# A change to a kernel

A Trainium2 kernel in Tile. Each change is traced through the code before it is run; then its result is given, and at the end why.

## The inputs

From the reference program:

~~~python
D_MODEL = 1024
BATCH = 1
SEQ = 512
DEPTH = 2
N_A_LAYERS = DEPTH // 2
N_B_LAYERS = DEPTH - N_A_LAYERS
D_FF = 2816
RWKV_HEAD = 64
RWKV_HEADS = D_MODEL // RWKV_HEAD
LORA_DECAY = 64
LORA_AAA = 64
LORA_GATE = 160
RWKV_LN_EPS = 64e-5
N_SHIFT_MIX = 6
DIFF_HEAD = 64
DIFF_HEADS = D_MODEL // (2 * DIFF_HEAD)
DIFF_V_HEAD = 2 * DIFF_HEAD
Q_BLOCK = 128
NORM_EPS = 1e-6
SUBLN_EPS = 1e-5
DEPTH_2 = 1
GRID_W = 64
CTX_LEN = 256
MLA_HEADS = 8
MLA_NOPE = 64
MLA_ROPE = 32
MLA_V = 64
Q_LORA = 256
KV_LORA = 128
MLA_WIDTH = MLA_HEADS * MLA_V
NA_HEADS = 8
NA_DIM = 64
NA_KR = 8
NA_KC = 16
NA_WIDTH = NA_HEADS * NA_DIM
ROPE_THETA = 10000.0
EPS = 1e-6
KV_SPLITS = (KV_LORA, MLA_ROPE, NA_WIDTH, NA_WIDTH)
Q_SPLITS = (Q_LORA, MLA_WIDTH, NA_WIDTH, NA_WIDTH, D_MODEL, D_MODEL)
KV_COLS = KV_LORA + MLA_ROPE + 2 * NA_WIDTH
IN_WIDTH = KV_COLS + Q_LORA + MLA_WIDTH + 2 * NA_WIDTH + 2 * D_MODEL
_drawn_inputs = setup_inputs
def setup_inputs(seed=0):
    out = dict(first_inputs(seed))
    for name, value in second_inputs(seed + 1).items():
        if name != "x":
            out[name + "_2"] = value
    return out
def setup_inputs(seed=0):
    import zlib
    import numpy as np
    out = dict(_drawn_inputs(seed))
    spreads = {}
    factors = {'ffn_norm': 3.217,
     'mix_norm': 4.511,
     'rwkv_w1': 8.0,
     'rwkv_w2': 8.0,
     'rwkv_a0': 4.823,
     'rwkv_k_k': 64.0,
     'rwkv_k_a': 8.0,
     'rwkv_ln_g': 53.89,
     'rwkv_ln_b': 50.595,
     'kv_norm': 6.767,
     'k_norm': 8.0,
     'diff_q_norm': 8.0,
     'diff_subln': 64.0,
     'ctx_2': 7.004,
     'c_ctx_2': 2.956,
     'b_mod_2': 8.0,
     'norm_g_2': 8.0,
     'g_cq_2': 8.0,
     'w_uq_2': 6.849,
     'g_ckv_2': 8.0,
     'rpb_2': 64.0}
    for name, (base, spread) in spreads.items():
        noise = np.random.default_rng([zlib.crc32(name.encode()), seed]).standard_normal(out[name].shape)
        drawn = base * np.exp(spread * noise) if base else spread * noise
        out[name] = __import__('jax').numpy.asarray(drawn.astype(out[name].dtype))
    for name, factor in factors.items():
        out[name] = (out[name] * factor).astype(out[name].dtype)
    return out
~~~

## The kernel

This version passes the check below. Parts that the changes do not touch are left out, as marked.

~~~python
import math
from contextlib import ExitStack, contextmanager
import numpy as np
import concourse.bass as bass
import concourse.tile as tile
from concourse import mybir
F32 = mybir.dt.float32
F32R = mybir.dt.float32r
I32 = mybir.dt.int32
AF = mybir.ActivationFunctionType
ALU = mybir.AluOpType
AX = mybir.AxisListType
PSUM = bass.MemoryType.PSUM
DRAM = bass.MemoryType.DRAM
P = 128
T = 512
C = 1024
NK = 8
# ... lines 19 to 25 stand in the diff
EPS2 = 1e-6
VEC1024 = [
    "ffn_norm00", "ffn_norm01", "ffn_norm10", "ffn_norm11", "mix0", "mix1",
    "mu0", "mu1", "mu2", "mu3", "mu4", "mu5",
    "a0", "k_k", "k_a", "r_k", "ln_g", "ln_b", "kv_norm",
    "norm_g2", "final_g", "c2", "cc2", "bm0", "bm1", "bm2",
# ... lines 32 to 34 left out
def fm(v):
    return np.ascontiguousarray(np.asarray(v).reshape(-1, P).T)
# ... lines 37 to 43 left out
def pack(inp):
    a = {k: np.asarray(v) for k, v in inp.items()}
    o = {}
    o["xT"] = np.ascontiguousarray(a["x"][0].T.reshape(NK, P, T).transpose(1, 0, 2))
# ... lines 48 to 58 left out
    for i in range(3):
        vecs[f"bm{i}"] = a["b_mod_2"][0, i * C:(i + 1) * C]
# ... lines 61 to 71 left out
    kp = lambda w: np.ascontiguousarray(w.reshape(NK, P, -1).transpose(1, 0, 2).reshape(P, -1))
# ... lines 73 to 76 left out
    o["w_kvk"] = pack_rhs(a["w_kv"][:, :C])
    o["w_kvv"] = pack_rhs(a["w_kv"][:, C:])
# ... lines 79 to 97 left out
    o["w_mod"] = np.ascontiguousarray(a["w_mod_2"][0].reshape(NK, P, 3, C).transpose(2, 0, 1, 3))
    o["ctxT"] = np.ascontiguousarray(a["ctx_2"][0].T.reshape(NK, P, 256).transpose(1, 0, 2))
    o["rpbT"] = rpb_layout(a["rpb_2"][0])
    g = a["g_cq_2"][0]
    o["vec2"] = np.stack([two(a["k_norm"]), two(a["diff_q_norm"][0]), a["diff_subln"][0],
# ... lines 103 to 108 left out
def pack_rhs(w):
    k, m = w.shape
    return np.ascontiguousarray(w.reshape(k // P, P, m // T, T).transpose(2, 1, 0, 3).reshape(m // T, P, -1))
def rpb_layout(rpb):
# ... lines 113 to 117 left out
    for b in range(4):
# ... lines 119 to 124 left out
        out.append(np.where(ok[None], rpb[:, ro, co], np.float32(NEG)))
# ... lines 126 to 161 left out
class K:
    def __init__(self, tc, es, I):
        self.tc, self.nc, self.I = tc, tc.nc, I
# ... lines 165 to 168 left out
        self.hp = pool("hp", 16)
        self.wp = pool("wp", 3)
        self.st = pool("st", 2)
        self.sm = pool("sm", 4)
        self.dr = pool("dr", 1, space=DRAM)
# ... lines 174 to 187 left out
        self.vec2 = self.cp.tile([P, 6], F32, name="vec2")
        nc.scalar.dma_start(self.vec2, I["vec2"])
    @contextmanager
    def phase(self, name, banks=None):
        self.banks = banks or {"A": 2, "B": 3, "C": 3}
        with self.tc.tile_pool(name=name, bufs=1, reuse_waits="tile") as u:
            with self.tc.tile_pool(name=name + "ps", bufs=1, space=PSUM, reuse_waits="tile") as self.ps:
                yield u
# ... lines 196 to 198 left out
    def unit(self, tag, bufs, dt=F32, w=T):
        self.n += 1
        return self.u.tile([P, w], dt, tag=tag, name=f"{tag}{self.n}", bufs=bufs)
    def hunit(self, dt=F32):
        self.n += 1
        return self.hp.tile([P, T], dt, tag="h", name=f"hl{self.n}")
    def bank(self, tag, name="ps"):
        self.n += 1
        return self.ps.tile([P, T], F32, tag=tag, name=f"{name}{self.n}", bufs=self.banks[tag])
    def stage(self, dt=F32, tag="gn", w=T):
        self.n += 1
        return self.st.tile([P, w], dt, tag=tag, name=f"{tag}{self.n}",
                            bufs={"gn": 3, "h": 2, "sq": 2, "sqa": 1, "R": 1}[tag])
    def small(self, w, tag, bufs=2, dt=F32):
        self.n += 1
        return self.sm.tile([P, w], dt, tag=tag, name=f"{tag}{self.n}", bufs=bufs)
    def tiny(self, w, tag, bufs=2, dt=F32):
        self.n += 1
        return self.u.tile([P, w], dt, tag=tag, name=f"{tag}{self.n}", bufs=bufs)
    def wraw(self, src, n):
        self.n += 1
        raw = self.wp.tile([P, 1024], F32, tag="raw", name=f"raw{self.n}", bufs=3)
        self.nc.sync.dma_start(raw[:, :n * P], src)
        return raw
    def wload(self, src, n, own=False):
        nc = self.nc
        w = n * P
        raw = self.wraw(src, n)
        pool, bufs, tag = (self.u, 1, "own") if own else (self.wp, 3, "w")
        hi = pool.tile([P, 1024], F32R, tag=tag + "hi", name=f"whi{self.n}", bufs=bufs)
        lo = pool.tile([P, 1024], F32R, tag=tag + "lo", name=f"wlo{self.n}", bufs=bufs)
# ... lines 230 to 237 left out
    def proj(self, out, src, hl):
        for _ in self.proj_steps(out, src, hl):
            pass
# ... lines 241 to 259 left out
    def rsqrt(self, x, w, eps, mul, tag="rq", op=None):
        nc = self.nc
        fam = "rq" if tag == "rtok" else tag
        sm = self.small if tag == "rtok" else self.tiny
        a, y, t = (sm(w, f"{fam}_{n}", bufs=1) for n in "ayt")
        z = self.small(w, tag) if tag == "rtok" else self.tiny(w, tag, bufs=1 if tag == "kn_r" else 2)
# ... lines 266 to 269 left out
        s = sm(w, f"{fam}_s", bufs=1, dt=I32)
# ... lines 271 to 277 left out
    def rstd_tok(self, acc, n, eps):
        nc = self.nc
        ps = self.bank("A", "ssp")
        for b in range(4):
            nc.tensor.matmul(ps[:, b:b + 1], acc[:, b * P:(b + 1) * P], self.ones[:, 0:1], start=True, stop=True)
        return self.rsqrt(ps[:, 0:4], 4, eps, 1.0 / n, tag="rtok")
    def bcast(self, r, nb, bank="A"):
        nc = self.nc
        pr = self.bank(bank, "rbp")
        d = self.stage(tag="sq")
        d3 = d[:, 0:nb * P].rearrange("p (b t) -> p b t", b=nb)
        nc.vector.tensor_copy(d3, r.rearrange("p (b o) -> p b o", o=1).broadcast_to([P, nb, P]))
        for b in range(nb):
            nc.tensor.transpose(pr[:, b * P:(b + 1) * P], d[:, b * P:(b + 1) * P], self.ident)
        R = self.stage(tag="R")
        nc.scalar.copy(R[:, 0:nb * P], pr[:, 0:nb * P])
# ... lines 294 to 296 left out
    def ffn(self, pre, l, s, nxt, perm=False):
        nc = self.nc
        x = self.x
        hl = pre.hl
        with self.phase("ffn") as self.u:
            R = pre.R()
            hh = []
            mod = self.modulation() if (l, s) == (0, 0) else iter(())
            for j in range(NF):
                pg, pu = self.bank("B", "pg"), self.bank("C", "pu")
                self.proj(pg, self.I[f"wi{l}{s}"][j, 0], hl)
                self.proj(pu, self.I[f"wi{l}{s}"][j, 1], hl)
                gn = self.stage()
                nc.vector.tensor_tensor(gn, pg, R, op=ALU.mult)
                nc.scalar.activation(gn, gn, AF.Silu)
                nc.gpsimd.tensor_tensor(gn, gn, R, op=ALU.mult)
                h = self.stage(tag="h")
                nc.vector.tensor_tensor(h, pu, gn, op=ALU.mult)
                next(mod, None)
# ... lines 316 to 322 stand in the diff
                    t = self.stage(tag="h")
                    nc.vector.scalar_tensor_tensor(t, po, 0.5, x[c], op0=ALU.mult, op1=ALU.add)
                    nc.scalar.copy(x[c].rearrange("p (c r) -> p c r", r=8), t.rearrange("p (r c) -> p c r", r=8))
                else:
                    nc.vector.scalar_tensor_tensor(x[c], po, 0.5, x[c], op0=ALU.mult, op1=ALU.add)
                if nxt is not None:
                    nxt.add(c)
    def tok_proj(self, src, hl, tags, use):
        mm = self.nc.tensor.matmul
        ws = [self.wload(src[:, c * 1024:(c + 1) * 1024], 8, c == 3) for c in range(4)]
        for i in range(len(tags)):
            o = self.bank(tags[i], "ptk")
            for k in range(NK):
                xh, xl = hl[k](i)
                s = slice((k % 2) * T, (k % 2) * T + T)
# ... lines 338 to 340 left out
                mm(o, xl, wh, start=False, stop=k == NK - 1)
            use(i, o)
    def head_norm_tok(self, src, hl, rtok, gain, out, tag, ttag="C"):
# ... lines 344 to 346 left out
        def use(i, o):
            t = self.unit("hn", 4)
            nc.scalar.activation(t, o, AF.Copy, scale=rtok[:, i:i + 1])
            sq = self.stage(tag="sq")
            nc.gpsimd.tensor_tensor(sq, t, t, op=ALU.mult)
            nc.vector.tensor_reduce(ss[:, i * 8:i * 8 + 8], sq.rearrange("p (h d) -> p h d", h=8), axis=AX.X, op=ALU.add)
            ts.append(t)
# ... lines 354 to 366 left out
    def shared_kv(self, pre, nxt):
        nc, I = self.nc, self.I
        self.kd = self.dr.tile([NK, P, T], F32, name="kd")
        self.vd = self.dr.tile([P, 4, C], F32, name="vd")
        hl = self.tok_slices(pre.hl)
        with self.phase("kv") as self.u:
            rtok = pre.rtok()
            pre.R()
            for q in range(2):
                def out(m, pt):
                    k = self.unit("kn", 3)
                    nc.scalar.activation(k, pt, AF.Copy, scale=self.vec2[:, 0:1])
                    nc.sync.dma_start(self.kd[4 * q + m], k)
                self.head_norm_tok(I["w_kvk"][q], hl, rtok, None, out, "B")
            for q in range(2):
                def use(i, o):
                    v = self.unit("vn", 3)
                    nc.scalar.activation(v, o, AF.Copy, scale=rtok[:, i:i + 1])
                    nc.sync.dma_start(self.vd[:, i, q * T:(q + 1) * T], v)
                self.tok_proj(I["w_kvv"][q], hl, "BBBB", use)
            for k in range(NK):
                nxt.add(k)
    def mix(self, h, i, k):
        nc = self.nc
        t = self.stage()
        nc.scalar.activation(t, h[k], AF.Copy, scale=self.omu[:, i * 8 + k:i * 8 + k + 1])
        nc.vector.scalar_tensor_tensor(t[:, 1:], h[k][:, :T - 1], self.v(f"mu{i}", k), t[:, 1:], op0=ALU.mult, op1=ALU.add)
        return t
    def time_mix(self, pre, nxt):
        nc, I = self.nc, self.I
        mm = nc.tensor.matmul
        ck = lambda t: t.rearrange("p (c t) -> p c t", t=64)
        mb = lambda mask, n: mask.rearrange("p (o t) -> p o t", o=1).broadcast_to([P, n, 64])
        HR = [slice(0, 64), slice(64, 128)]
        dram = lambda n, s: self.dr.tile(s, F32, name=n)
        xs, bvd, bond = dram("xs", [P, NK, T]), dram("bvd", [NK, P, T]), dram("bond", [NK, P, T])
        Xd = [dram(f"Xd{g}", [8, P, 8, 4, 64]) for g in range(2)]
        ABd = [dram(f"ABd{g}", [2, 4, 2, 8, 32, 32]) for g in range(2)]
# ... lines 405 to 413 stand in the diff
            lw = lambda src, p=P: self.load(self.unit("lw", 3), src, p)
            hun = self.hunit
            R = pre.R()
            c0 = VCOL["mu0"]
            self.omu = self.tiny(48, "omu", bufs=1)
            nc.vector.tensor_scalar(self.omu, self.vec[:, c0:c0 + 48], -1.0, 1.0, op0=ALU.mult, op1=ALU.add)
# ... lines 420 to 432 stand in the diff
            nc.scalar.activation(th[0:64], pw[0:64, :], AF.Tanh)
            nc.vector.memset(th[64:65], 1.0)
            nc.scalar.copy(ta[0:64], pa[0:64, :])
            G = [dict() for _ in range(2)]
            def xunit():
                self.n += 1
                return self.xp.tile([P, T], F32, tag="x", name=f"xu{self.n}")
            def yn():
                self.n += 1
                return self.u.tile([P, 4, T], F32, tag="YN", name=f"YN{self.n}", bufs=2)
            def pre1(g):
                D = G[g]
                gs = slice(g * T, (g + 1) * T)
# ... lines 446 to 448 left out
                for b in range(4):
                    pu = self.bank("A", "pu")
# ... lines 451 to 453 left out
                D["A"] = []
                for m in range(4):
                    pm = self.bank("A", "pm")
                    mm(pm, a2[0:64, m * P:(m + 1) * P], ta[0:64, :], start=True, stop=True)
                    D["A"].append(hun())
                    nc.scalar.activation(D["A"][m], pm, AF.Sigmoid, bias=self.v("a0", 4 * g + m))
                    yield 860
                D["E"], D["Ei"], D["fs"], D["e0"] = [], [], self.tiny(32, "fs"), self.tiny(32, "e0", bufs=1)
                fs, e0 = ck8(D["fs"]), ck8(D["e0"])
                for m in range(4):
                    pd = self.bank("A", "pd")
                    for b in range(4):
                        mm(pd[:, b * P:(b + 1) * P], sig[b][:, m * P:(m + 1) * P], self.tri, start=True, stop=True)
                    e, ei = xunit(), xunit()
                    nc.scalar.activation(e, pd, AF.Exp)
                    nc.scalar.activation(ei, pd, AF.Exp, scale=-1.0)
                    nc.vector.tensor_tensor(fs[:, m, 0:7], ck(e)[:, 0:7, 63], ck(ei)[:, 1:8, 31], op=ALU.mult)
                    nc.vector.tensor_copy(e0[:, m, :], ck(e)[:, :, 31])
                    nc.vector.memset(ck(e)[:, :, 31], 1.0)
                    nc.vector.memset(ck(ei)[:, :, 31], 1.0)
                    D["E"].append(e)
                    D["Ei"].append(ei)
                    yield 860
            ck8 = lambda t: t.rearrange("p (m c) -> p m c", c=8)
            def kout(g, i, src):
                pk = [self.bank("A", "pk") for _ in range(4)]
                G[g]["p%d" % i] = pk
                for c in range(4):
                    wh, wl = self.wload(src[g][:, c * 1024:(c + 1) * 1024], 8)
                    for j in range(2):
                        k = 2 * c + j
                        hi, lo = self.split(self.mix(h, i, k), self.unit("mx", 4, F32R), self.unit("mx", 4, F32R))
                        for m in range(4):
                            s = slice(j * T + m * P, j * T + (m + 1) * P)
                            self.mm3(pk[m], wh[:, s], wl[:, s], hi, lo, k == 0, k == 7)
                            yield 640
            def kdone(g):
                D = G[g]
                ssb = self.bank("D", "ssb")
                kk, km = [], []
                for m in range(4):
                    v, pk = 4 * g + m, D["p1"][m]
                    sq = self.stage(tag="sq")
                    nc.scalar.activation(sq, pk, AF.Square, scale=self.v("k_k", v))
                    t = self.stage(tag="h")
                    nc.scalar.activation(t, D["A"][m], AF.Identity, scale=self.v("k_a", v), bias=oka[:, v:v + 1])
                    kk.append(f("kk"))
                    nc.scalar.activation(kk[m], pk, AF.Copy, scale=self.v("k_k", v))
                    km.append(hun())
                    nc.vector.tensor_tensor(km[m], pk, t, op=ALU.mult)
                    headsums(ssb, m, sq)
                    yield 860
                D["kr"] = self.rsqrt(ssb[:, 0:32], 32, 1e-24, None, tag="kn_r", op=ALU.max)
                D["at"], D["bt"], D["kt"], D["km"], D["U"] = kk, [], [], km, []
# ... lines 508 to 511 left out
            def headbc(r, m):
                L = self.stage(tag="sq")
                lb = r.rearrange("p (b m h) -> p b m h", b=4, m=4)[:, :, m, :]
                nc.vector.tensor_copy(L.rearrange("p (b h d) -> p b h d", b=4, h=2),
                                      lb.rearrange("p b (h o) -> p b h o", o=1).broadcast_to([P, 4, 2, 64]))
                pr = self.bank("D", "pr")
                for b in range(4):
                    nc.tensor.transpose(pr[:, b * P:(b + 1) * P], L[:, b * P:(b + 1) * P], self.ident)
                return pr
            def knorm(g):
# ... lines 522 to 529 stand in the diff
                    nc.gpsimd.tensor_tensor(t, D["A"][m], Ei, op=ALU.mult)
                    bt = f("bt")
                    nc.vector.scalar_tensor_tensor(bt, kk[m], -1.0, t, op0=ALU.mult, op1=ALU.mult)
# ... lines 533 to 538 stand in the diff
                    D["kt"].append(kt)
                    self.spill(Xd[g], XAT, m, kk[m])
                    pab = small16(lambda o, c, hd: mm(o, bt[HR[hd], c], kk[m][HR[hd], c], start=True, stop=True))
                    U = Ut[:, m, :]
                    nc.vector.tensor_tensor(ck(U), ck(pab), mb(self.mS, 8), op=ALU.mult)
                    D["U"].append(U)
                    for b in range(2):
                        for hd in range(2):
                            q = 64 * hd + 32 * b
                            nc.sync.dma_start(ABd[g][b, m, hd].rearrange("c s t -> s c t"), ck(U)[q:q + 32, :, 32 * b:32 * b + 32])
# ... lines 549 to 561 left out
            def masked(lt, rt, mask, out):
                p = small16(lambda o, c, hd: mm(o, lt[HR[hd], c], rt[HR[hd], c], start=True, stop=True))
                nc.vector.tensor_tensor(ck(out), ck(p), mb(mask, 8), op=ALU.mult)
# ... lines 565 to 569 left out
            def subst(g):
                self.n += 1
                AL = self.wp.tile([P, 1024], F32, tag="raw", name=f"AL{g}", bufs=3)
                nc.sync.dma_start(AL, ABd[g].rearrange("b m h c s t -> (b m h c) (s t)"))
                A3 = AL.rearrange("p (s t) -> p s t", s=32)
                nc.vector.memset(AL[:, 0:1024:33], 1.0)
                for t in range(1, 32):
                    for i0 in range(0, t, 16):
                        n = min(16, t - i0)
                        w = t - i0
                        tmp = self.stage(tag="h")
                        tv = tmp[:, 0:n * w].rearrange("p (i s) -> p i s", i=n)
                        col = A3[:, i0:t, t].rearrange("p (o s) -> p o s", o=1).broadcast_to([P, n, w])
                        nc.vector.tensor_tensor(tv, A3[:, i0:i0 + n, i0:t], col, op=ALU.mult)
                        nc.vector.tensor_reduce(A3[:, i0:i0 + n, t], tv, axis=AX.X, op=ALU.add)
                    if t % 8 == 7:
                        yield 4000
                nc.sync.dma_start(WLd[g].rearrange("b m h c s t -> (b m h c) (s t)"), AL)
            def rdone(g):
                D = G[g]
                D["rt"] = []
                for m in range(4):
                    v, pr = 4 * g + m, D["p0"][m]
                    rt = f("rt")
                    nc.vector.tensor_tensor(rt, pr, D["E"][m], op=ALU.mult)
                    rk = self.stage(tag="sq")
                    nc.vector.scalar_tensor_tensor(rk, pr, self.v("r_k", v), D["km"][m], op0=ALU.mult, op1=ALU.mult)
                    D["rt"].append(rt)
                    self.spill(Xd[g], XRT, m, rt)
                    pb = self.bank("D", "pb")
                    mm(pb, self.bones, rk, start=True, stop=True)
                    bon = tr()
                    nc.scalar.copy(bon, pb)
                    nc.sync.dma_start(bond[v], bon)
                    yield 860
            def prepb(g):
                D = G[g]
                for m in range(4):
                    self.spill(Xd[g], XBH, m, tokens(D["bt"][m], ident2, tr()))
                    yield 1350
                    self.spill(Xd[g], XRB, m, masked(D["bt"][m], D["rt"][m], self.mI, tr()))
                    yield 1350
            def merge(g):
                D = G[g]
                for m in range(4):
                    U = D["U"][m]
                    for b in range(2):
                        for hd in range(2):
                            q = 64 * hd + 32 * b
                            nc.sync.dma_start(ck(U)[q:q + 32, :, 32 * b:32 * b + 32], WLd[g][b, m, hd].rearrange("c s t -> s c t"))
                    WT = self.stage(tag="h")
# ... lines 621 to 626 left out
                    YT = self.stage(tag="sq")
# ... lines 628 to 636 left out
                    for hd in range(2):
                        q = 64 * hd
                        nc.vector.tensor_copy(ck(U)[q:q + 32, :, 32:64], pw_[q:q + 32, 0:256].rearrange("p (c t) -> p c t", t=32))
                    self.spill(Xd[g], XW, m, U)
                    yield 900
            def vdone(g):
                G[g]["vt"] = []
                for m in range(4):
                    vt = f("vt")
                    nc.scalar.copy(vt, G[g]["p2"][m])
                    G[g]["vt"].append(vt)
                yield 0
            def prepc(g, ms):
                D = G[g]
                for m in ms:
                    vt = D["vt"][m]
                    bv = tr()
                    self.load(bv, bond[4 * g + m])
                    nc.gpsimd.tensor_tensor(bv, bv, vt, op=ALU.mult)
                    nc.sync.dma_start(bvd[4 * g + m], bv)
                    V = tokens(vt, cent2, tr())
                    yield 1350
                    at, kt, rt = D["at"][m], D["kt"][m], D["rt"][m]
                    pr_ = lambda l, r: (lambda o, c, hd: mm(o, l[HR[hd], c], r[HR[hd], c], start=True, stop=True))
                    t = masked(kt, at, self.mS, tr())
                    yield 1350
                    self.spill(Xd[g], XP, m, prod(t, V, tr()))
                    yield 1350
                    t = tokens(kt, ident2, tr())
                    yield 1350
                    self.spill(Xd[g], XKV, m, prod(t, V, tr()))
                    yield 1350
                    t = masked(kt, rt, self.mI, tr())
                    yield 1350
                    self.spill(Xd[g], XY, m, prod(V, t, tr()))
                    yield 1350
            cs = lambda name: self.tiny(256, "cs", bufs=5)
            m4 = lambda t: t.rearrange("p (m t) -> p m t", m=4)
            def chain(g):
                D = G[g]
# ... lines 677 to 679 left out
                for c in range(8):
                    self.n += 1
                    ld = self.u.tile([P, 8, 4, 64], F32, tag="ld", name=f"ld{self.n}", bufs=2)
# ... lines 683 to 691 left out
                    else:
                        pu = self.bank("C", "pu")
# ... lines 694 to 698 left out
                    psa = self.bank("C", "psa")
# ... lines 700 to 705 left out
                    if c < 7:
                        pss = self.bank("C", "pss")
# ... lines 708 to 726 left out
            def gnorm(g):
                YN = G[g]["YN"]
                ps = self.bank("D", "pv2")
                for m in range(4):
                    sq = self.stage(tag="sq")
                    nc.scalar.activation(sq, YN[:, m, :], AF.Square)
                    headsums(ps, m, sq)
                    yield 430
                r = self.rsqrt(ps[:, 0:32], 32, 64e-5, 1.0 / 64, tag="kn_r")
                for m in range(4):
                    nc.vector.tensor_tensor(YN[:, m, :], YN[:, m, :], headbc(r, m), op=ALU.mult)
                    yield 860
            def glora():
                g1 = [lw(I["g1"][:, q * 480:min(1280, (q + 1) * 480)]) for q in range(3)]
                p0, p1 = self.bank("A", "pg0"), self.bank("A", "pg1")
                for m in range(NK):
                    xg = self.mix(h, 5, m)
                    gw = g1[m // 3][:, (m % 3) * 160:(m % 3) * 160 + 160]
                    mm(p0, gw[:, 0:128], xg, start=m == 0, stop=m == 7)
                    yield 860
                    mm(p1[0:32, :], gw[:, 128:160], xg, start=m == 0, stop=m == 7)
                    yield 860
                self.gs = self.unit("th", 2), self.unit("th", 2)
                nc.scalar.activation(self.gs[0], p0, AF.Sigmoid)
                nc.scalar.activation(self.gs[1][0:32], p1[0:32, :], AF.Sigmoid)
            def final(g):
                D = G[g]
                gs = slice(g * T, (g + 1) * T)
                g2a, g2b = lw(I["g2"][0:128, gs]), lw(I["g2"][128:160, gs], 32)
                D["z"] = []
                for m in range(4):
                    v, ms = 4 * g + m, slice(m * P, (m + 1) * P)
                    pm = self.bank("A", "pm")
                    mm(pm, g2a[:, ms], self.gs[0], start=True, stop=False)
                    yield 860
                    mm(pm, g2b[0:32, ms], self.gs[1][0:32, :], start=False, stop=True)
                    bv = self.load(tr(), bvd[v])
                    z = self.stage()
                    nc.vector.scalar_tensor_tensor(z, D["YN"][:, m, :], self.v("ln_g", v), bv, op0=ALU.mult, op1=ALU.add)
                    nc.vector.scalar_tensor_tensor(z, z, self.v("ln_b", v), pm, op0=ALU.add, op1=ALU.mult)
                    D["z"].append(self.split(z, self.unit("f", 16, F32R), self.unit("f", 16, F32R)))
                    yield 860
            def out_part(g):
                for m in range(NK):
                    if g == 0:
                        self.x[m] = self.load(xunit(), xs[:, m, :])
                    po = self.bank("A", "po")
                    yield from self.proj_steps(po, I["w_o"][g, m], G[g]["z"])
                    nc.vector.tensor_tensor(self.x[m], self.x[m], po, op=ALU.add)
# ... lines 776 to 792 stand in the diff
        while n > 0:
            c = next(g, None)
            if c is None:
                return
            yield c
            n -= c
    def between(self, lead, *streams):
        fill = self.zipped(*streams)
        debt = 0
        for want in lead:
            debt += want
            while debt > 0:
                c = next(fill, None)
                if c is None:
                    break
                debt -= c
        for _ in fill:
            pass
    def zip(self, *streams):
        for _ in self.zipped(*streams):
            pass
    def zipped(self, *streams):
        st = [[0.0, i, [iter(g) for g in s]] for i, s in enumerate(streams)]
        while st:
            s = min(st)
            while s[2]:
                try:
                    c = next(s[2][0])
                    s[0] += c
                    yield c
                    break
                except StopIteration:
                    s[2].pop(0)
            if not s[2]:
                st.remove(s)
# ... lines 828 to 832 left out
    def diff_attn(self, pre, nxt):
        nc, I = self.nc, self.I
# ... lines 835 to 837 left out
        hl = self.tok_slices(pre.hl)
        with self.phase("diff") as self.u:
            rtok = pre.rtok()
            dist, lam = self.unit("dist", 1), self.unit("lam", 1, w=400)
# ... lines 842 to 852 left out
            nc.vector.tensor_scalar(sub, self.vec2[:, 2:3], 1.0 - li, None, op0=ALU.mult)
            gq = self.tiny(8, "gq", bufs=1)
            for hd in range(8):
                nc.vector.tensor_scalar(gq[:, hd:hd + 1], self.vec2[:, 1:2], 2.0 ** (hd - 2), None, op0=ALU.mult)
            qs, oh = [], []
            def project(q):
                def out(m, pt):
                    t = self.unit("q", 6)
                    nc.scalar.activation(t, pt, AF.Copy, scale=gq[:, 4 * q + m:4 * q + m + 1])
                    qs.append(t)
                self.head_norm_tok(I["w_q"][q], hl, rtok, None, out, "AB"[q == 0], "AC"[q == 0])
            def attend(hd):
                kt, vt = self.unit("kt", 2), self.unit("vt", 2)
# ... lines 866 to 868 left out
                o = self.unit("o", 3)
                po = self.bank("B", "po")
                so, rc4 = self.tiny(4, "so"), self.tiny(4, "rc4")
                for i in range(4):
                    n = (i + 1) * P
                    s = slice(i * P, (i + 1) * P)
                    mx, sm = (self.tiny(2, t, bufs=4) for t in ("mx", "sm"))
                    rc, ra = (self.tiny(1, t, bufs=4) for t in ("rc", "ra"))
                    st = []
                    pss = [self.bank("C", "pss")[:, 0:n] for _ in range(2)]
# ... lines 879 to 881 left out
                    for mp in range(2):
                        st.append(self.unit("s", 6)[:, 0:n])
# ... lines 884 to 895 left out
                    aT = self.unit("aT", 2)
# ... lines 897 to 903 left out
                sq = self.stage(tag="h")
                nc.scalar.activation(sq, o, AF.Square)
                nc.vector.tensor_reduce(so, i4(sq), axis=AX.X, op=ALU.add)
                pend.append((o, so))
                if hd % 4 == 3:
                    finish(*pend.pop())
            def finish(o, so):
# ... lines 911 to 916 left out
                oh.append(self.split(pt, self.unit("oh", 16, F32R), self.unit("oh", 16, F32R), sub))
            pend = []
            def out_part(g, last):
                for m in range(NK):
                    po = self.bank("BC"[m % 2] if last else "A", "po")
# ... lines 922 to 933 left out
    def modulation(self):
        nc, I = self.nc, self.I
        mm = nc.tensor.matmul
        sc = self.cp.tile([P, 16], F32, name="sc")
        nc.scalar.activation(sc, self.vec[:, VCOL["c2"]:VCOL["c2"] + 16], AF.Silu)
        self.mod = self.cp.tile([P, 2, 24], F32, name="mod")
        b0 = VCOL["bm0"]
        for t in range(3):
            acc = [self.u.tile([P, C], F32, tag="ma", name=f"ma{t}{j}", bufs=2) for j in range(2)]
            for k in range(NK):
                w = self.u.tile([P, C], F32, tag="mw", name=f"mw{t}{k}", bufs=1)
                nc.sync.dma_start(w, I["w_mod"][t, k])
                for j in range(2):
                    s = sc[:, 8 * j + k:8 * j + k + 1]
                    if k:
                        nc.vector.scalar_tensor_tensor(acc[j], w, s, acc[j], op0=ALU.mult, op1=ALU.add)
                    else:
                        nc.vector.tensor_scalar(acc[j], w, s, None, op0=ALU.mult)
                yield
            pm = self.bank("A", "pmod")
            for j in range(2):
                for m in range(NK):
                    mm(pm[:, 8 * j + m:8 * j + m + 1], acc[j][:, m * P:(m + 1) * P], self.ones[:, 0:1], start=True, stop=True)
                nc.vector.tensor_tensor(self.mod[:, j, 8 * t:8 * t + 8], pm[:, 8 * j:8 * j + 8], self.vec[:, b0 + 8 * t:b0 + 8 * t + 8], op=ALU.add)
        self.G2 = self.cp.tile([P, 2, 8], F32, name="G2")
        g0 = VCOL["norm_g2"]
        for j in range(2):
            nc.vector.scalar_tensor_tensor(self.G2[:, j, :], self.mod[:, j, 8:16], 1.0, self.vec[:, g0:g0 + 8], op0=ALU.add, op1=ALU.mult)
    def latent(self, t, w, n, bank="A"):
        nc = self.nc
        mm = nc.tensor.matmul
        acc = None
        for i, (x, _, _, _) in enumerate(t):
            q = self.stage(tag="sqa" if i == 0 else "sq")
            nc.scalar.activation(q[:, 0:w], x, AF.Square)
            if i:
                nc.vector.tensor_tensor(acc[:, 0:w], acc[:, 0:w], q[:, 0:w], op=ALU.add)
            else:
                acc = q
        nb = w // P
        ps = self.bank(bank, "ssl")
        for b in range(nb):
            mm(ps[:, b:b + 1], acc[:, b * P:(b + 1) * P], self.ones[:, 0:1], start=True, stop=True)
        r = self.rsqrt(ps[:, 0:nb], nb, EPS2, 1.0 / n, tag="ln_r")
        R = self.bcast(r, nb, bank)
        for x, g, hi, lo in t:
# ... lines 980 to 1004 stand in the diff
                o = q * W + b * P
# ... lines 1006 to 1020 stand in the diff
            for k in range(NK):
                s_ = slice(k * M, (k + 1) * M)
                self.mm3(p[0:M, 0:W], hi[:, s_], lo[:, s_], hc[k][0], hc[k][1], k == 0, k == 7)
                if k % 2:
# ... lines 1025 to 1031 stand in the diff
        yield 1500
        p = yield from proj(I["w_kr"], 64)
        t = self.stage(w=W)
        nc.scalar.copy(t[0:32], p[0:32, 0:W])
        nc.sync.dma_start(self.krcd, t[0:32])
        for m in range(4):
            p = yield from proj(I["w_kb"][m])
            t = self.stage(w=W)
            nc.scalar.copy(t, p[:, 0:W])
            nc.sync.dma_start(self.kbcd[:, m, :], t)
        pv = [self.bank("A", "pvc") for _ in range(2)]
        for c in range(4):
            wh, wl = self.wload(I["w_vb"][0][:, c * 1024:(c + 1) * 1024], 8)
            for j in range(2):
                k, s = 2 * c + j, slice(j * T, (j + 1) * T)
                for b in range(2):
                    xh, xl = (t[:, b * P:(b + 1) * P] for t in hc[k])
# ... lines 1049 to 1052 left out
        for b in range(2):
            t = self.stage()
            nc.scalar.copy(t, pv[b])
            nc.sync.dma_start(self.vbcd[:, b, :], t)
    def second(self, pre, out):
        nc, I = self.nc, self.I
        mm = nc.tensor.matmul
# ... lines 1060 to 1072 stand in the diff
            mod = self.mod
            xs2 = self.dr.tile([P, NK, T], F32, name="xs2")
            hl = []
            for k in range(NK):
                nc.sync.dma_start(xs2[:, k, :], x[k])
                t = self.stage()
                nc.vector.scalar_tensor_tensor(t, x[k], self.G2[:, 0, k:k + 1], R, op0=ALU.mult, op1=ALU.mult)
                hi, lo = self.hunit(F32R), self.hunit(F32R)
                nc.scalar.activation(hi, t, AF.Identity, bias=mod[:, 0, k:k + 1])
                nc.vector.scalar_tensor_tensor(lo, t, mod[:, 0, k:k + 1], hi.bitcast(F32), op0=ALU.add, op1=ALU.subtract)
                hl.append((hi, lo))
            na = lambda dt=F32: self.unit("na", 27, dt)
            def project(src, name="pp", tag="A"):
# ... lines 1086 to 1089 left out
            for m in range(4):
                p = project(I["w_qb"][m], tag="B")
                qb.append(na())
                nc.scalar.activation(qb[m], p, AF.Copy, scale=0.125)
                p = project(I["w_kb"][m], tag="C")
                kb.append(na())
                nc.vector.tensor_copy(kb[m], p)
            def use(i, o):
                vb.append(na())
                nc.scalar.copy(vb[i], o)
            self.tok_proj(I["w_vb"][0], self.tok_slices(hl), "BCBC", use)
            for b in range(3):
# ... lines 1102 to 1104 left out
                vsh.append(t)
            for q in range(2):
                t = na()
                nc.sync.dma_start(t, self.kbcd[:, 2 * q:2 * q + 2, :].rearrange("p a t -> p (a t)"))
                kbc += [t[:, 0:256], t[:, 256:512]]
                t = na()
                nc.sync.dma_start(t, self.vbcd[:, q, :])
                vb.append(t)
            def attend(po, sm, i, parts, scale, vs):
                w = sum(p.shape[-1] for p, _ in parts)
                s = self.unit("s", 3, w=768)
                mx = self.tiny(2, "mx", bufs=4)
                c = 0
                srcs = []
                for j, (p, bias) in enumerate(parts):
                    n = p.shape[-1]
                    if bias is not None:
                        nc.vector.tensor_tensor_reduce(out=s[:, c:c + n], in0=p, in1=bias, scale=1.0, scalar=-3e38,
                                                       op0=ALU.add, op1=ALU.max, accum_out=mx[:, j:j + 1])
                        srcs.append(s[:, c:c + n])
                    else:
                        nc.vector.tensor_reduce(mx[:, j:j + 1], p, axis=AX.X, op=ALU.max)
                        srcs.append(p)
# ... lines 1128 to 1134 left out
                pT = self.unit("pT", 2, w=768)
                for c0 in range(0, w, T):
                    n = min(T, w - c0)
# ... lines 1138 to 1150 left out
            gd = self.dr.tile([24, P, T], F32, name="gd")
            def gate(i):
                w = I[("w_za", "w_zb", "w_ga", "w_ga", "w_gb", "w_gb")[i // 4]]
                pz = project(w[i % 8 if i >= 8 else i % 4], "pz")
                z = self.stage()
                nc.scalar.activation(z, pz, AF.Silu if i < 8 else AF.Sigmoid)
                nc.sync.dma_start(gd[i], z)
            def gload(i):
                z = self.stage()
# ... lines 1160 to 1168 left out
            def xunit():
                self.n += 1
                return self.xp.tile([P, T], F32, tag="x", name=f"xu{self.n}")
            Os, oa, ob = [], [], []
            for h in range(8):
                bt = self.unit("kq", 2, w=1024)
# ... lines 1175 to 1180 left out
                for b in range(4):
                    pa = self.bank("C", "pa")
# ... lines 1183 to 1260 left out
            def mla(h, po, sm, qa, k_, kc_):
                for qi in range(4):
                    pa, pb = self.bank("C", "pa"), self.bank("C", "pb")
# ... lines 1264 to 1304 left out
            acc = None
            for m in range(NK):
# ... lines 1307 to 1315 left out
                if m == 0:
                    acc = q
                else:
                    (nc.vector if m == 7 else nc.gpsimd).tensor_tensor(acc, acc, q, op=ALU.add)
            R = self.rstd_bc(self.rstd_tok(acc, C, EPS2))
# ... lines 1321 to 1323 left out
class Prep:
    def __init__(self, K, gain, like=None):
        self.K, self.gain, self.like = K, gain, like
        self.hl, self.acc, self.r, self.Rt = [], None, None, None
# ... lines 1328 to 1341 left out
    def rtok(self):
        if self.r is None:
            self.r = self.K.rstd_tok(self.acc, C, NORM_EPS)
        return self.r
# ... lines 1346 to 1352 left out
def build(tc, I, out, stages=STAGES):
    with ExitStack() as es:
        k = K(tc, es, I)
        pre = {"ffn00": Prep(k, "ffn_norm00"), "tm": Prep(k, None), "ffn01": Prep(k, "ffn_norm01"),
# ... lines 1357 to 1385 left out
~~~

## The check

Each version is built for the chip and then run in the instruction-level simulator with its race detector on. The run must end, and the outputs must be finite and agree with the reference within bounds. A version can fail by a data race, a semaphore race, a deadlock, NaN or inf, wrong values, a read of memory that it has not written, or a refusal by the build. The simulator fills memory that was never written with NaN and refuses most reads of bytes that still belong to an earlier tile. Tile gives a tile its slot at its first write; tiles of one tag take their slots in the order in which the code first writes them, while other ready work may be reordered; a deadlock over slots is found when the kernel is built. The race detector takes semaphore waits and drains, with what follows from them, as order. Queue order serves between TensorE's matmuls and transposes, except in the row-tile case below; on another engine it does not order a compute instruction's write after an earlier compute instruction's read, whatever the distance. It also counts as data races, when nothing orders them, two engines on one PSUM bank and 32-partition quadrant, reads included; two matmuls from different row tiles of one tiling mode into one bank and quadrant; and two Pool instructions in which different Q7 cores both read or both write the same 16 partitions, the cores being counted from each operand's start partition. A wait on an engine's compute instruction covers its earlier compute instructions. Most reads of SBUF or PSUM bytes last written under another tensor's name are refused, padding included.

## Change 1, to the kernel above

~~~diff
--- before.py
+++ after.py
@@ -19,7 +19,8 @@
 DFF = 2816
 NF = DFF // P
 FILL = 2
-CTX_FIRST = 18000
+CTX_START = 10000
+CTX_FIRST = 6000
 OUT_FIRST = 12000
 CH1, CH2, CH3 = 700, 700, 900
 NORM_EPS = 1e-6
@@ -316,7 +317,10 @@
                 hh.append(self.split(h, self.unit("hh", 44, F32R), self.unit("hh", 44, F32R)))
             for _ in mod:
                 pass
+            cin = self.context_in() if (l, s) == (0, 0) else iter(())
             for c in range(NK):
+                next(cin, None)
+                next(cin, None)
                 po = self.bank("BC"[c % 2], "po")
                 self.proj(po, self.I[f"wo{l}{s}"][c], hh)
                 if perm:
@@ -405,9 +409,7 @@
         WLd = [dram(f"WLd{g}", [2, 4, 2, 8, 32, 32]) for g in range(2)]
         XP, XKV, XY, XRB, XBH, XAT, XRT, XW = range(8)
         if not hasattr(self, "mod"):
-            with self.phase("mod") as self.u:
-                for _ in self.modulation():
-                    pass
+            self.alone()
         with self.phase("tm", {"A": 4, "B": 1, "C": 1, "D": 2}) as self.u:
             f = lambda name: self.unit("f", 16)
             tr = lambda: self.unit("tr", 6)
@@ -420,13 +422,14 @@
             oka = self.tiny(8, "oka", bufs=1)
             nc.vector.tensor_scalar(oka, self.vec[:, VCOL["k_a"]:VCOL["k_a"] + 8], -1.0, 1.0, op0=ALU.mult, op1=ALU.add)
             w1, a1 = lw(I["w1"]), lw(I["a1"])
+            ctx = self.context(lambda: self.stage(w=256))
+            self.zip([self.some(ctx, CTX_START)])
             h = []
+            pw, pa = self.bank("A", "pw"), self.bank("A", "pa")
             for m in range(NK):
                 h.append(hun())
                 nc.vector.scalar_tensor_tensor(h[m], self.x[m], self.v("mix0", m), R, op0=ALU.mult, op1=ALU.mult)
                 nc.sync.dma_start(xs[:, m, :], self.x[m])
-            pw, pa = self.bank("A", "pw"), self.bank("A", "pa")
-            for m in range(NK):
                 mm(pw[0:64, :], w1[:, m * 64:m * 64 + 64], self.mix(h, 3, m), start=m == 0, stop=m == 7)
                 mm(pa[0:64, :], a1[:, m * 64:m * 64 + 64], self.mix(h, 4, m), start=m == 0, stop=m == 7)
             th, ta = self.unit("th", 2), self.unit("th", 2)
@@ -522,8 +525,9 @@
                 D = G[g]
                 kk, km, r = D["at"], D["km"], D["kr"]
                 Ut = yn()
+                prs = [headbc(r, 0)]
                 for m in range(4):
-                    pr = headbc(r, m)
+                    pr = prs[m]
                     E, Ei = D["E"][m], D["Ei"][m]
                     nc.vector.tensor_tensor(kk[m], kk[m], pr, op=ALU.mult)
                     t = self.stage(tag="h")
@@ -533,6 +537,8 @@
                     a3, e3 = ck(kk[m]), ck(E)
                     nc.vector.tensor_tensor(a3[:, :, 1:64], a3[:, :, 1:64], e3[:, :, 0:63], op=ALU.mult)
                     nc.vector.tensor_tensor(a3[:, :, 0], a3[:, :, 0], ck8(D["e0"])[:, m, :], op=ALU.mult)
+                    if m < 3:
+                        prs.append(headbc(r, m + 1))
                     kt = f("kt")
                     nc.gpsimd.tensor_tensor(kt, km[m], Ei, op=ALU.mult)
                     D["bt"].append(bt)
@@ -776,17 +782,16 @@
                     if g and nxt is not None:
                         nxt.add(m)
             run = self.zip
-            run([pre1(0), kout(0, 1, I["w_k"]), kdone(0)])
+            run([ctx, pre1(0), kout(0, 1, I["w_k"]), kdone(0)])
             run([knorm(0)], [kout(0, 0, I["w_r"]), rdone(0)])
             run([subst(0)], [prepb(0)], [kout(0, 2, I["w_v"]), vdone(0)])
             run([prepc(0, [0, 1])], [pre1(1), kout(1, 1, I["w_k"])])
-            run([prepc(0, [2, 3]), merge(0)], [kdone(1), kout(1, 0, I["w_r"]), rdone(1)])
-            self.between(chain(0), [knorm(1), self.zipped([subst(1)], [prepb(1)])], [kout(1, 2, I["w_v"]), vdone(1)])
-            ctx = self.context(hun, xunit, tr)
-            run([prepc(1, [0]), merge(1), prepc(1, [1, 2, 3])], [glora(), gnorm(0), self.some(ctx, CTX_FIRST)])
+            run([prepc(0, [2, 3]), merge(0)], [kdone(1), kout(1, 0, I["w_r"]), rdone(1), knorm(1)])
+            self.between(chain(0), [self.zipped([subst(1)], [prepb(1)])], [kout(1, 2, I["w_v"]), vdone(1), self.zipped([glora()], [prepc(1, [0, 1])])])
+            run([prepc(1, [2]), merge(1), prepc(1, [3])], [gnorm(0), final(0)])
             o0 = out_part(0)
             with self.tc.manual_schedule(engines={nc.tensor.engine}):
-                self.between(chain(1), [ctx, final(0), self.some(o0, OUT_FIRST)])
+                self.between(chain(1), [self.some(o0, OUT_FIRST)])
             run([gnorm(1)], [o0])
             run([final(1), out_part(1)])
     def some(self, g, n):
@@ -980,25 +985,22 @@
             self.nc.vector.scalar_tensor_tensor(x, x, g, R[:, 0:w], op0=ALU.mult, op1=ALU.mult)
             if hi is not None:
                 self.split(x, hi, lo)
-    def context(self, hun, xun, tr):
+    def context_in(self):
         nc, I = self.nc, self.I
-        V2 = self.vec2
         W = 256
-        dt_ = lambda n, s, dt=F32: self.dr.tile(s, dt, name=n)
-        self.nkcd, self.krcd = dt_("nkcd", [P, W]), dt_("krcd", [32, W])
-        self.kbcd, self.vbcd = dt_("kbcd", [P, 4, W]), dt_("vbcd", [P, 2, T])
         cx = []
-        for q in range(4):
-            t = xun()
-            nc.sync.dma_start(t, I["ctxT"][:, 2 * q:2 * q + 2, :].rearrange("p a t -> p (a t)"))
-            cx += [t[:, 0:W], t[:, W:2 * W]]
-        acc = self.stage(tag="sqa")
+        for q in range(2):
+            t = self.u.tile([P, C], F32, tag="ma", name=f"cx{q}", bufs=2)
+            nc.sync.dma_start(t, I["ctxT"][:, 4 * q:4 * q + 4, :].rearrange("p a t -> p (a t)"))
+            cx += [t[:, i * W:i * W + W] for i in range(4)]
+        acc = self.u.tile([P, C], F32, tag="mw", name="cacc", bufs=1)[:, 0:T]
         for q in range(4):
             sq = acc if q == 0 else self.stage(tag="sq")
             nc.scalar.activation(sq[:, 0:W], cx[2 * q], AF.Square)
             nc.scalar.activation(sq[:, W:2 * W], cx[2 * q + 1], AF.Square)
             if q:
                 nc.gpsimd.tensor_tensor(acc, acc, sq, op=ALU.add)
+            yield
         ps = self.bank("A", "ssc")
         for b in range(2):
             for q in range(2):
@@ -1006,15 +1008,30 @@
                 nc.tensor.matmul(ps[:, b:b + 1], acc[:, o:o + P], self.ones[:, 0:1], start=q == 0, stop=q == 1)
         r = self.rsqrt(ps[:, 0:2], 2, NORM_EPS, 1.0 / C, tag="ln_r")
         Rc = self.bcast(r, 2, "A")
-        hc = []
+        yield
+        self.hc = []
         for k in range(NK):
             t = self.stage(w=W)
             nc.vector.scalar_tensor_tensor(t, cx[k], self.G2[:, 1, k:k + 1], Rc[:, 0:W], op0=ALU.mult, op1=ALU.mult)
-            u = hun(F32R)
+            u = self.hunit(F32R)
             nc.scalar.activation(u[:, 0:W], t, AF.Identity, bias=self.mod[:, 1, k:k + 1])
             nc.vector.scalar_tensor_tensor(u[:, W:], t, self.mod[:, 1, k:k + 1], u[:, 0:W].bitcast(F32), op0=ALU.add, op1=ALU.subtract)
-            hc.append((u[:, 0:W], u[:, W:]))
-        yield 1000
+            self.hc.append((u[:, 0:W], u[:, W:]))
+            yield
+    def alone(self):
+        with self.phase("mod") as self.u:
+            for _ in self.modulation():
+                pass
+            for _ in self.context_in():
+                pass
+    def context(self, tr):
+        nc, I = self.nc, self.I
+        V2 = self.vec2
+        W = 256
+        hc = self.hc
+        dt_ = lambda n, s, dt=F32: self.dr.tile(s, dt, name=n)
+        self.nkcd, self.krcd = dt_("nkcd", [P, W]), dt_("krcd", [32, W])
+        self.kbcd, self.vbcd = dt_("kbcd", [P, 4, W]), dt_("vbcd", [P, 2, T])
         def proj(src, M=P):
             hi, lo = self.wload(src, 8 * M // P)
             p = self.bank("A", "pc")
@@ -1025,7 +1042,7 @@
                     yield 640
             return p
         p = yield from proj(I["w_ckv"][0])
-        ckv = tr()[:, 0:W]
+        ckv = tr()
         nc.scalar.copy(ckv, p[:, 0:W])
         self.latent([(ckv, V2[:, 5:6], None, None)], W, 128)
         nc.sync.dma_start(self.nkcd, ckv)
@@ -1060,13 +1077,10 @@
         V2 = self.vec2
         x = self.x
         if not hasattr(self, "mod"):
-            with self.phase("mod") as self.u:
-                for _ in self.modulation():
-                    pass
-        with self.phase("ctx") as self.u:
-            pre.rtok()
-            if not hasattr(self, "vbcd"):
-                for _ in self.context(self.hunit, lambda: self.unit("cx", 4), lambda: self.unit("ck", 1)):
+            self.alone()
+        if not hasattr(self, "vbcd"):
+            with self.phase("ctx") as self.u:
+                for _ in self.context(lambda: self.unit("ck", 1, w=256)):
                     pass
         with self.phase("sec") as self.u:
             R = pre.R()
~~~

### Trace

1. The hunks in order.
- Constants: `CTX_START = 10000` is added and `CTX_FIRST` changes.
- ffn: `context_in()` is stepped twice per output column when (l, s) is (0, 0).
- time_mix head: `self.alone()` replaces the inline modulation. `ctx` starts before `h`, and `pw`, `pa` join the `h` loop.
- knorm: `headbc` runs one m ahead, in tag D.
- Run order: ctx comes first, knorm(1) moves before chain(0), glora and prepc(1,[0,1]) move under chain(0), and final(0) moves before chain(1).
- context: it is split. cx goes to tag "ma", acc to "mw", hc to hp tag "h", and ckv to stage "gn".
- second: `alone()` is called and `pre.rtok()` goes away.

2. Does `context_in` finish inside ffn? Its yields are 4 + 1 + 8 = 13, so the 14th `next` ends it. The loop makes 8 × 2 = 16. At c = 0 the first two squares are done, at c = 2 the broadcast, and at c = 6 the end. `self.hc` therefore has eight entries before time_mix. `self.mod` and `self.G2` are written because `for _ in mod: pass` drains modulation first.

3. New operands in `context_in`. `cx{q}` is [128, 1024]; the source `ctxT[:, 4q:4q+4, :]` is 4 × 256 = 1024 wide, and index 4q+i matches `cx[k]`. Tag "ma" has 2 slots for cx0 and cx1, after the last modulation accumulators. `cacc` takes the single "mw" slot after the last weight, and columns 0:512 are written by the two Squares before any add. The Pool add has only SBUF operands. Matmul column reads reach q·256 + b·128 + 128 ≤ 512. Tag A has 2 banks for `ssc` and `rbp`. Nothing is read unwritten.

4. SBUF space in the ffn phase. hh takes 44 × 2048 = 90112 and ma + mw take 12288, making 102400. The new ln_r tiles add four single-buffer ones and one double, about 6 × 32 = 192, giving 102592. The tm phase holds f 32768, tr 12288, lw 6144, mx 8192, th 4096, YN 16384, ld 16384, cs 5120 = 101376, plus omu 192, oka 32, fs 256, e0 128, kn_r about 640 and ln_r about 192: about 102816. The ffn phase stays below a phase that already fits beside the same outer pools.

5. hp slots (16). In ffn00, `pre.hl` is last read in the j loop, so the eight hc tiles get slots. `h` takes 8 more, total 16. `D["A"]` and `km` of group 0 need 8: ctx stands before pre1(0) in the same stream, so all hc readers precede them. Later, A(1) takes over A(0) after knorm(0), as earlier. Prep("tm", None) has no gain; whether its `add` takes hp tiles lies in left-out lines.

6. Tag "R" has one slot. Suspicion: `R = pre.R()` is live until the `h` loop, while ctx runs first. `some(ctx, 10000)`: ckv 4 × 640 = 2560, then `latent`, whose `bcast` writes a second "R"; then 4060 after the 1500, kr 6620, kb0 9180, and kb1 stops at 10460. So the second R is written earlier in code than the eight readers of the first. Does this close a cycle? The copy into R2 waits for the eight `scalar_tensor_tensor(h[m], self.x[m], ..., R)`. Those need x[m], R and an hp slot, nothing from ctx: neither gn, nor a bank, nor R2. They are ready VectorE work and may be placed ahead. `pw`, `pa` and the mixes are not among R's readers. The wait is one-way; no stale R is read, since R2 gets its slot only after the release.

7. The same place, tag gn (3 slots): ckv, kr and kb0 fill it, and the mixes follow. ckv is released after its in-place multiply and the nkcd DMA, which wait on R2 and so on the `h` writes, never on a mix. Tag A (4 banks) at the pause holds the half-accumulated `pc` of kb1, then `pw` and `pa`: 3. The groups are open in different banks, so one start flag does not clear another's bits; the Trainium skill's PSUM page makes the clear per bank and quadrant. Tag sqa: `pre.R()` has read the accumulator in code before `latent` takes sqa.

8. Generator use: `some` calls `next(g)` on ctx and does not close it, so `run([ctx, pre1(0), ...])` resumes at kb1, k = 5. kbcd and vbcd are complete before second.

9. knorm, tag D (2 banks). First writes: pr0, pr1, pab0, pr2, pab1, and so on up to pr3, pab2, pab3. pr0 is freed by the kk[0] multiply, pab0 takes that slot and is freed by the U multiply; pr1 is freed by the kk[1] multiply, which needs no D bank. rdone's `pb` is freed by its own copy. `if m < 3` makes exactly four entries.

10. knorm(1) in the fifth run, tag f (16). Its stream reaches knorm(1) at 3440 + 20480 + 3440 = 27360; the other ends at 2 × 7 × 1350 + 8 × 900 = 26100. So prepc(0) has given back its tiles: kk 4, rt 4, kt 4, vt 4 = 16. YN (2): Ut(0) dies in merge(0), Ut(1) has the other slot, and chain(0) follows on Ut(0)'s.

11. Under chain(0), vdone(1) comes at cost 20480, while prepb(1) has passed 9450 of 10800. vt[3] then waits on bt[3], whose last reader `masked(D["bt"][3], ...)` is slightly later in code. That reader needs a D bank and a tr slot; before it tr holds only bv0 and V0 of 6. vt[3] holds a pk bank in A, which the masked step does not use. It resolves. glora's `pg0`, `pg1` wait only for pk banks. Its "th" tiles follow the last use of `ta` in pre1(1), and prepc(1,[0,1]) stands after vdone(1).

12. final(0) beside prepc(1,[2]) and prepc(1,[3]): f holds at, kt, rt, vt for m = 2, 3, eight tiles, plus eight z = 16. bvd of group 0 was written in runs 4 and 5. merge(1) follows the drained subst(1), and all Xd[1] spills stand before chain(1). Under `manual_schedule` only chain(1) and out_part(0) remain on TensorE, with z already made. kn_r: kr(1) is finished in run 5 before gnorm(0) takes the slot.

13. second: with tm run, `mod` and `vbcd` exist, so the altered fallback is skipped. The helpers small16, merge's middle and chain's loads are left out.

14. Weighing: no certain fault was found. The riskiest new access is the second "R" tile written by latent's `bcast` before the first one's readers in code; it is closed by the `h[m]` line, whose operands depend on nothing in ctx. Remaining doubt lies in slot order through hidden lines. The forecast is a pass, with a slot deadlock as the main alternative.

Verdict before the run: it passes the check (chance of passing: 75 in 100).

### Result

The version passed the check.

## Why change 1 passed

A near version deadlocked:

~~~text
DeadlockException: Deadlock detected!
Tile hl354_3108 (needed by I-3109, InstActivation from kernel.py::462) is waiting for a slot of tag 'h' of pool 'hp' (bufs=16); all of that tag's slots are held by hl236_2165, hl243_2259, hl245_2264, hl252_2358, hl254_2363, hl261_2457, hl263_2462, hl270_2556, hl317_2950, hl320_2961, hl323_2972, hl326_2983, hl329_2994, hl332_3005, hl335_3016, hl338_3027.
Tile whi391_3276 (needed by I-3278, InstTensorCopy from kernel.py::231) is waiting for a slot of tag 'whi' of pool 'wp' (bufs=3); all of that tag's slots are held by whi367_3163, whi379_3222, whi387_3257.
[cut]
~~~

From that version to this one:

~~~diff
--- before.py
+++ after.py
@@ -783,5 +783,5 @@
                         nxt.add(m)
             run = self.zip
-            run([ctx], [pre1(0), kout(0, 1, I["w_k"]), kdone(0)])
+            run([ctx, pre1(0), kout(0, 1, I["w_k"]), kdone(0)])
             run([knorm(0)], [kout(0, 0, I["w_r"]), rdone(0)])
             run([subst(0)], [prepb(0)], [kout(0, 2, I["w_v"]), vdone(0)])
~~~

The tightest place is tag `h` of pool `hp`, with 16 slots. `context_in` leaves eight `hc` tiles there and the `h` loop adds eight, so none is free when `pre1(0)` asks for `D["A"]`. `h` lives on in the later mixes, so only the last readers of `hc`, in `context`, can free slots. `run([ctx, pre1(0), kout(0, 1, I["w_k"]), kdone(0)])` puts them all before the first `D["A"]`. `D["A"]` and `km` then take exactly the eight freed slots.

The near version used `run([ctx], [pre1(0), ...])`. Its message shows hl354 waiting for an activation with 16 holders: by their numbering, likely the eight `hc` (hl236 to hl270) and the eight `h` (hl317 to hl338). The Sigmoid needs a slot that `ctx` frees only later in code. The `pm` product before it meanwhile keeps an "A" bank, and `ctx` draws `pc` and `pvc` from the same four banks. Its matmuls then stall and keep weight tiles, which fits whi391 waiting on three held `whi` slots. The exact link through the banks is likely; the message is cut.

The deciding rule is given with the check and fits the message: tiles of one tag are first written in code order, so a tile must not wait for a slot whose last reader stands behind it through another full tag. The build stopped, so nothing reached a chip.

The trace in hindsight. The forecast was right, and step 5 decided it: "ctx stands before pre1(0) in the same stream, so all hc readers precede them". Step 14 ranked the second "R" tile as the riskiest access, although the near version deadlocked over tag `h`.

Step 8 is false in "resumes at kb1, k = 5": the yields come after k = 1 and k = 3, the sum reaches 10460 at the second of them, and the loop resumes at k = 4.

Step 5 left Prep("tm", None) open on left-out lines; the pass shows that any such use did no harm to slots. Step 13's hidden helpers were not traced either. The pass also settles the one-way wait of step 6, the bank order of step 9 and the `f` handover of step 11.

To carry over. When long-lived tiles are made earlier and fill a pool tag together with others, check that their last readers stand in code before the next tile of that tag, or at least do not wait behind it through another full tag. Interleaving the two streams, as the near version did, can put a waiting tile in front of those readers.
